# A change to a kernel

A Trainium2 kernel in raw Bass. Each change is traced through the code before it is run; then its result is given, and at the end why.

## The inputs

From the reference program:

~~~python
D_MODEL = 1024
BATCH = 1
SEQ = 512
DEPTH = 2
EPS = 1e-6
MLSTM_HEADS = 4
MLSTM_HEAD_DIM = 128
MLSTM_WIDTH = MLSTM_HEADS * MLSTM_HEAD_DIM
MLSTM_CHUNK = 128
CONV_GROUPS = 4
CONV_CH = D_MODEL // 2
CONV_K = 3
IN0_WIDTH = 4 * MLSTM_WIDTH + 2 * MLSTM_HEADS + 3 * CONV_CH
MIX0_WIDTH = MLSTM_WIDTH + CONV_CH
SB_HEADS = 16
SB_HEAD_DIM = D_MODEL // SB_HEADS
SB_BLOCK = 128
PEER_HEADS = 8
PEER_NKEYS = 128
PEER_EXPERTS = PEER_NKEYS * PEER_NKEYS
PEER_QDIM = 256
PEER_HALF = PEER_QDIM // 2
PEER_TOPK = 16
PEER_TOKEN_BLOCK = 128
kernel_name = "hybrid_mlstm_conv_stickbreak_peer"
_drawn_inputs = setup_inputs
def setup_inputs(seed: int = 0) -> dict:
    key = jax.random.key(seed)
    ks = iter(jax.random.split(key, 40))
    nrm = lambda shape, s: jax.random.normal(next(ks), shape, jnp.float32) * s
    gain = lambda n: 1.0 + 0.02 * jax.random.normal(next(ks), (n,), jnp.float32)
    D = D_MODEL
    inp = {}
    inp["x"] = nrm((BATCH, SEQ, D), 1.0)
    inp["c"] = nrm((BATCH, D), 1.0)
    inp["l0_ada_w"] = nrm((D, 6 * D), 0.2 * D ** -0.5)
    inp["l0_ada_b"] = nrm((6 * D,), 0.01)
    inp["l0_norm_mix"] = gain(D)
    inp["l0_w_in"] = nrm((D, IN0_WIDTH), D ** -0.5)
    inp["l0_b_igate"] = nrm((MLSTM_HEADS,), 0.5)
    inp["l0_b_fgate"] = jnp.linspace(3.0, 6.0, MLSTM_HEADS, dtype=jnp.float32) + nrm((MLSTM_HEADS,), 0.1)
    inp["l0_conv_w"] = nrm((CONV_K, CONV_CH), CONV_K ** -0.5)
    inp["l0_mlstm_norm"] = gain(MLSTM_WIDTH)
    inp["l0_w_out"] = nrm((MIX0_WIDTH, D), MIX0_WIDTH ** -0.5)
    inp["l0_norm_ffn"] = gain(D)
    inp["l0_peer_wq"] = nrm((D, PEER_HEADS * PEER_QDIM), D ** -0.5)
    inp["l0_peer_k1"] = nrm((PEER_NKEYS, PEER_HALF), PEER_HALF ** -0.5)
    inp["l0_peer_k2"] = nrm((PEER_NKEYS, PEER_HALF), PEER_HALF ** -0.5)
    inp["l0_peer_u"] = nrm((PEER_EXPERTS, D), D ** -0.5)
    inp["l0_peer_v"] = nrm((PEER_EXPERTS, D), PEER_HEADS ** -0.5)
    inp["l1_ada_w"] = nrm((D, 6 * D), 0.2 * D ** -0.5)
    inp["l1_ada_b"] = nrm((6 * D,), 0.01)
    inp["l1_norm_mix"] = gain(D)
    inp["l1_w_qkv"] = nrm((D, 3 * D), D ** -0.5)
    inp["l1_q_norm"] = gain(SB_HEAD_DIM)
    inp["l1_k_norm"] = gain(SB_HEAD_DIM)
    inp["l1_w_out"] = nrm((D, D), D ** -0.5)
    inp["l1_norm_ffn"] = gain(D)
    inp["l1_peer_wq"] = nrm((D, PEER_HEADS * PEER_QDIM), D ** -0.5)
    inp["l1_peer_k1"] = nrm((PEER_NKEYS, PEER_HALF), PEER_HALF ** -0.5)
    inp["l1_peer_k2"] = nrm((PEER_NKEYS, PEER_HALF), PEER_HALF ** -0.5)
    inp["l1_peer_u"] = nrm((PEER_EXPERTS, D), D ** -0.5)
    inp["l1_peer_v"] = nrm((PEER_EXPERTS, D), PEER_HEADS ** -0.5)
    return inp
def setup_inputs(seed=0):
    import zlib
    import numpy as np
    out = dict(_drawn_inputs(seed))
    spreads = {}
    factors = {'l0_b_igate': 43.312,
     'l0_mlstm_norm': 2.868,
     'l1_ada_b': 2.75,
     'l1_norm_mix': 3.281,
     'l1_q_norm': 6.577,
     'l1_k_norm': 6.454,
     'l1_norm_ffn': 10.156}
    for name, (base, spread) in spreads.items():
        noise = np.random.default_rng([zlib.crc32(name.encode()), seed]).standard_normal(out[name].shape)
        drawn = base * np.exp(spread * noise) if base else spread * noise
        out[name] = __import__('jax').numpy.asarray(drawn.astype(out[name].dtype))
    for name, factor in factors.items():
        out[name] = (out[name] * factor).astype(out[name].dtype)
    return out
~~~

## The kernel

This version passes the check below. Parts that the changes do not touch are left out, as marked.

~~~python
from contextlib import ExitStack
import concourse.bass as bass
from concourse import mybir
F32 = mybir.dt.float32
F32R = mybir.dt.float32r
BF16 = mybir.dt.bfloat16
U32 = mybir.dt.uint32
ALU = mybir.AluOpType
ACT = mybir.ActivationFunctionType
AX_X = mybir.AxisListType.X
ds = bass.ds
P = 128
SEQ = 512
D = 1024
DC = D // P
EPS = 1e-6
CH = SEQ // P
HEADS = 4
SB_HEADS = 16
HD = D // SB_HEADS
PH = 8
TOPK = 16
NKEYS = 128
V_AHEAD = 3
KEPT = 4
A_RING = 8
UNIT = 4
U_EARLY = 26
QUAD = 4
FETCHED = P
DENSE_T = SEQ - FETCHED
DENSE_C = DENSE_T // P
PICKS = PH * TOPK
U_ROWS, V_ROWS = 4, 4
QUADS = DENSE_T // QUAD
QUAD_FROM = U_EARLY * DC + 12
LOW_AHEAD = 2
BATCH = 48
PIECES = 4
NBATCH = DENSE_T // BATCH
BATCH_QUADS = BATCH // QUAD
def quad_step(q):
# ... lines 43 to 48 stand in the diff
    if n < ROWS_FROM:
        return range(0)
    return range(min(PICKS, 5 * (n - ROWS_FROM) // 4), min(PICKS, 5 * (n - ROWS_FROM + 1) // 4))
U_DOTS = max(rows_of(n).stop for n in range(U_EARLY, NKEYS))
Z_AT = PICKS - U_DOTS + 2
LOWEST = -3.0e38
PAIRS = ((0, 1, 16), (1, 3, 8), (3, 7, 4), (7, 15, 2), (15, 16, 1))
N_PAIRS = sum((end - first) * w for first, end, w in PAIRS)
PAIR_FROM = [sum((min(a, end) - min(a, first)) * w for first, end, w in PAIRS) for a in range(TOPK)]
MASKED = -1.0e30
HEADS_FROM = 13
ADA_FROM = 6
NO_SIGN = 0x7FFFFFFF
N_IN = 29
N_OUT = DC
N_WQ = 2 * PH
N_DENSE = 2 * NKEYS
N_QKV = 3 * DC
IN0 = 0
OUT0 = IN0 + N_IN
WQ0 = OUT0 + N_OUT
DENSE0 = WQ0 + N_WQ
QKV1 = DENSE0 + N_DENSE
OUT1 = QKV1 + N_QKV
WQ1 = OUT1 + N_OUT
DENSE1 = WQ1 + N_WQ
N_TILES = DENSE1 + N_DENSE
WQ = (WQ0, WQ1)
DENSE = (DENSE0, DENSE1)
OUTP = (OUT0, OUT1)
RING = 4
LEAD = 3
ADA = 6 * DC
def evacuators():
    dense = "a" * NKEYS + "n" * (NKEYS - DC) + "d" * DC
    layer = "d" * N_OUT + "a" * N_WQ + dense
    return "a" * N_IN + layer + "a" * N_QKV + layer
COUNTS = {"scores": N_WQ, "sc": N_WQ, "ranked": N_WQ, "gate_arg": 1, "gate_exp": 1, "ex": 3, "ex_tp": 3,
          "exT": 5, "hot": QUADS, "one": QUADS, "one_lo": QUADS, "gate_lo": 1, "g_mm": QUADS, "g_hi": QUADS, "g_out": QUADS, "stored0": 16 * PIECES * ((NBATCH + 1) // 2), "stored1": 16 * PIECES * (NBATCH // 2), "picked": 2,
          "h_rows": 1, "h_copied": 1, "v_row": 16 * PICKS // V_ROWS, "dotted": PICKS, "z_gel": 2,
          "added": PICKS, "acc": DENSE_C - 1, "y_rows": 2 * DENSE_C, "turned": DC,
          "gel_stored": 16 * (NKEYS // 4 - 1), "unit0": 16 * NKEYS // UNIT - 16, "unit1": 16 * NKEYS // UNIT, "product": NKEYS, "a_hi": NKEYS,
          "acted": NKEYS}
NORMS = ("n0", "f0", "n1", "f1")
NORM_COUNTS = {"sq": DC, "acc": DC, "sum": 1, "var": 1, "std": 1, "diag": 2, "rstd": 1, "y": DC, "hi": DC, "lo": DC}
SHIFT = {"n0": (0, 0), "f0": (0, 3 * DC), "n1": (1, 0), "f1": (1, 3 * DC)}
def counted(layer):
    return {name: n * layer for name, n in COUNTS.items()}
def normed(tag, name):
    return NORMS.index(tag) * NORM_COUNTS[name]
OUT_DOTS, V_DOTS, QKV_DOTS = 6, 18, 12
V_COL = OUT_DOTS
QKV_COL = V_COL + V_DOTS
OUT1_COL = QKV_COL + QKV_DOTS
N_ADA = 10 * DC
ADA_SPARE = 4
EVAC = evacuators()
assert len(EVAC) == N_TILES
def emptied(kind, t):
    return EVAC[:t + 1].count(kind)
def build(nc, stream, x_t, c, ada, ada_b, gains, gate_b, conv_w, mnorm, keys, qk_norm, u0, v0, u1, v1, out_t):
    ctx = ExitStack()
    base = -(-nc.sbuf_base // 64) * 64
    limit = nc.sbuf_usable_end
    place = [base]
    def sb(name, shape, dt=F32):
        size = mybir.dt.size(dt)
        for n in shape[1:]:
            size *= n
        t = nc.alloc_sbuf_tensor_at(name, shape, dt, offset=place[0])
        place[0] += -(-size // 64) * 64
        assert place[0] <= limit, (name, place[0], limit)
        return t
    ident = sb("ident", [P, P])
    identb = sb("identb", [P, P], BF16)
    ones = sb("ones", [P, P])
    mean = sb("mean", [P, 1])
    ones_r = sb("ones_r", [P, P], F32R)
    root_mean = sb("root_mean", [P, CH])
    halfones = sb("halfones", [P, P])
# ... lines 129 to 148 left out
    raw = sb("raw", [P, RING, D])
# ... lines 150 to 225 left out
    i16f = sb("i16f", [P, CH * PH, 2, TOPK])
    topv = sb("topv", [P, CH, PH, TOPK])
    topi = sb("topi", [P, CH, PH, TOPK], U32)
    ex = sb("ex", [P, 3, CH, PH, TOPK])
    red = sb("red", [P, CH, PH])
    ranked_end = place[0]
    place[0] = arena + N_WQ * SEQ * 4
    pos = sb("pos", [P, 2, CH * PH * TOPK], U32)
    fifteen = sb("fifteen", [P, CH * PH * TOPK], U32)
    i16d = sb("i16d", [P, CH * PH, 2, TOPK])
    place[0] = ranked_end
    assert place[0] <= limit - 4 * SEQ * 4
    place[0] = arena
    stage = sb("stage", [P, 2, NKEYS, BATCH])
    exT = sb("exT", [P, 2, DENSE_T])
    expert = sb("expert", [P, PICKS])
    gate_lo = sb("gate_lo", [P, DENSE_T])
    hot = sb("hot", [P, 2, 2, QUAD, NKEYS], F32R)
    gate_hi = hot[:, 0, 0].rearrange("p t e -> p (t e)")[:, 0:DENSE_T]
    place[0] = max(place[0], ranked_end)
    h_rows = sb("h_rows", [P, D])
    row_of = sb("row_of", [P, PICKS], U32)
    share = sb("share", [P, PICKS])
    z = sb("z", [P, PICKS])
    u_rows = sb("u_rows", [P, U_ROWS, D])
    assert place[0] <= limit - 4 * DENSE_T * 4 - (limit % 64)
    place[0] = arena
    y_rows = sb("y_rows", [P, DENSE_C, D])
    place[0] = hot_at
    plane = sb("plane", [P, 2, QUAD, 2, NKEYS], F32R)
    gel_at = limit - 4 * DENSE_T * 4 - (limit % 64)
    place[0] = gel_at
    gel = sb("gel", [P, 4, DENSE_T])
    place[0] = arena
    gates = sb("gates", [P, 2, NBATCH, UNIT, BATCH])
    gin = sb("gin", [P, 2, UNIT, DENSE_T])
    a_hi = sb("a_hi", [P, A_RING, DENSE_T], F32R)
    a_lo = sb("a_lo", [P, A_RING, DENSE_T], F32R)
    assert place[0] <= ranked_end
    place[0] = h_lo_at
    v_rows = sb("v_rows", [P, V_ROWS, D])
    place[0] = h_hi_at
    fetched = sb("fetched", [P, D])
    g_dram = [nc.dram_tensor(f"g_dram{l}", (NBATCH, P, NKEYS, BATCH), F32, kind="Internal").ap()
              for l in range(2)]
    gel_dram = [nc.dram_tensor(f"gel_dram{l}", (NKEYS, P, DENSE_T), F32, kind="Internal").ap() for l in range(2)]
    banks = ctx.enter_context(nc.psum_tensor("banks", [P, RING, SEQ], F32))
    bank = [banks[:, i, :] for i in range(RING)]
    gbank = [ctx.enter_context(nc.psum_tensor(f"gbank{i}", [P, QUAD, 2, NKEYS], F32)) for i in range(2)]
    misc = [gbank[i // 2][:, 2 * (i % 2):2 * (i % 2) + 2].rearrange("p t n e -> p (t n e)") for i in range(4)]
    keys_at = bank[2][:, 0:NKEYS]
    high_part = bank[2][:, NKEYS:]
    posf = gbank[1][:].rearrange("p (n t) m e -> p n (t m e)", n=2)
    sums = [[misc[2], misc[3]], [bank[2], bank[3]], [bank[0], bank[1]]]
    sems = {}
    def S(name):
        if name not in sems:
            sems[name] = ctx.enter_context(nc.semaphore(name))
        return sems[name]
    landed = [S(f"landed{i}") for i in range(RING)]
    split_hi, split_lo, tile_done = S("split_hi"), S("split_lo"), S("tile_done")
    emptied_sem = {"a": S("emptied_a"), "d": S("emptied_d")}
    def wait(eng, sem, value):
        if isinstance(value, int) and value <= 0:
            return
        eng.wait_ge(sem, value)
    def zq(h, j, n):
        b = (bank, misc)[h % 2][min(j, 2)]
        return b[:, 0:P] if j == 3 else b[:, n * P:]
    def obank(h):
        return (bank, misc)[h % 2][3]
    together = (1, 2, 4, 4)
    block = ctx.enter_context(nc.Block())
    @block.sync
    def _(sp_):
        def load(i, s):
            sp_.dma_start(raw[:, s, :], stream[ds(i * RING + s, 1), :, :].rearrange("a p n -> p (a n)")
                          ).then_inc(landed[s], 16)
        for k in range(DC):
            if k < RING:
# ... lines 306 to 319 stand in the diff
        def link(ins, n=[0]):
            n[0] += 1
            ins.then_inc(S("pool_link"), 1)
            pool.wait_ge(S("pool_link"), n[0])
        for dst, src in ((adab, ada_b), (gain, gains), (gateb, gate_b), (convw, conv_w), (mnormc, mnorm),
                         (keysT, keys), (qkn, qk_norm)):
            pool.dma_start(dst[:], src).then_inc(S("small_landed"), 16)
        for t, v in ((ident, 0.0), (identb, 0.0), (ones, 1.0), (mean, 1.0 / D), (halfones, 1.0), (negtri, -1.0),
                     (masked, MASKED), (causal, 1.0), (rowsel, 0.0)):
            last = pool.memset(t[:], v)
        link(last)
        for t in (ident, identb):
            pool.affine_select(out=t[:], in_=t[:], compare_op=ALU.not_equal, fill=1.0, base=0,
                               pattern=[[-1, P]], channel_multiplier=1)
        pool.affine_select(out=rowsel[:], in_=rowsel[:], compare_op=ALU.not_equal, fill=1.0, base=0,
                           pattern=[[-1, HEADS], [0, P]], channel_multiplier=1)
        for t in (negtri, masked):
            pool.affine_select(out=t[:], in_=t[:], compare_op=ALU.is_ge, fill=0.0, base=0,
                               pattern=[[-1, P]], channel_multiplier=1)
        pool.affine_select(out=causal[:], in_=causal[:], compare_op=ALU.is_ge, fill=0.0, base=0,
                           pattern=[[1, P]], channel_multiplier=-1)
        pool.affine_select(out=halfones[:, 0:HD], in_=halfones[:, 0:HD], compare_op=ALU.is_ge, fill=0.0,
                           base=HD - 1, pattern=[[0, HD]], channel_multiplier=-1)
        pool.affine_select(out=halfones[:, HD:], in_=halfones[:, HD:], compare_op=ALU.is_ge, fill=0.0,
                           base=-HD, pattern=[[0, HD]], channel_multiplier=1)
        pool.iota(iota[:], [[1, P]], base=0, channel_multiplier=0,
                  allow_small_or_imprecise_dtypes=True).then_inc(S("const_ready"), 1)
        def low(t, off=0):
            s = t % RING
            pool.wait_ge(split_hi, t + 1 + off)
            pool.tensor_tensor(w_lo[:, s, :], raw[:, s, :], w_hi[:, s, :].bitcast(F32),
                               ALU.subtract).then_inc(split_lo, 1)
        def lows(first, end):
            wait(pool, split_lo, first)
            rounds = (end - first) // RING
            with pool.Fori(0, rounds) as i:
                for t in range(first, first + RING):
                    low(t, i * RING)
            for t in range(first + rounds * RING, end):
                low(t)
        def u_fetch(layer, j):
            past = counted(layer)
            wait(pool, S("dotted"), past["dotted"] + j - U_ROWS + 1)
            pool.indirect_dma_start(u_rows[:, j % U_ROWS, :], None, (u0, u1)[layer],
                                    bass.IndirectOffsetOnAxis(ap=row_of[:, j:j + 1], axis=0)
                                    ).then_inc(S(f"u_row{layer}_{j % U_ROWS}"), 16)
        def v_fetch(layer, j):
            past = counted(layer)
            wait(pool, S("added"), past["added"] + j - V_ROWS + 1)
            pool.indirect_dma_start(v_rows[:, j % V_ROWS, :], None, (v0, v1)[layer],
                                    bass.IndirectOffsetOnAxis(ap=row_of[:, j:j + 1], axis=0)
                                    ).then_inc(S(f"v_row{j % V_ROWS}"), 16)
        def peer(layer):
            past = counted(layer)
            for n in range(U_EARLY, U_GATED):
                if n == U_EARLY:
                    pool.wait_ge(S("picked"), past["picked"] + 2)
                    for j in range(U_ROWS - 1):
                        u_fetch(layer, j)
                low(DENSE[layer] + n + LOW_AHEAD)
                for j in rows_of(n):
                    u_fetch(layer, j + U_ROWS - 1)
            for j in range(rows_of(U_GATED).start + U_ROWS - 1, min(PICKS, U_DOTS + U_ROWS - 1)):
                u_fetch(layer, j)
            pool.wait_ge(tile_done, DENSE[layer] + NKEYS)
            for j in range(PICKS):
                v_fetch(layer, j)
                if U_DOTS + U_ROWS - 1 + j < PICKS:
                    u_fetch(layer, U_DOTS + U_ROWS - 1 + j)
        lows(0, DENSE0 + U_EARLY + LOW_AHEAD)
        peer(0)
        lows(DENSE0 + 2 * NKEYS, DENSE1 + U_EARLY + LOW_AHEAD)
        peer(1)
    @block.scalar
    def _(act):
        def high(t, off=0):
            if t >= N_TILES:
                return
            s = t % RING
            act.wait_ge(landed[s], 16 * (t // RING + 1) + off * (16 // RING))
            wait(act, tile_done, t - RING + 1 + off)
            act.activation(w_hi[:, s, :], raw[:, s, :], ACT.Copy).then_inc(split_hi, 1)
# ... lines 402 to 412 left out
        def ada_load(n, off=0):
            wait(act, S("ada_used"), n - 1 + off)
            src = ada[ds(2 * DC + n + off, 1), :, :].rearrange("a p n -> p (a n)")
# ... lines 416 to 420 left out
        def spare_load(tile, col, first, i):
            if i >= ADA_SPARE:
                act.wait_ge(S("ada_used"), 4 * DC + col + i - ADA_SPARE + 1)
            b = (first + i) % ADA_SPARE
# ... lines 425 to 475 left out
        for m in range(N_IN):
# ... lines 477 to 485 left out
            which, k = divmod(m - 1, 4)
# ... lines 487 to 500 left out
            if HEADS_FROM <= m < N_IN - 1:
                head_work(*divmod(m - HEADS_FROM, 4))
# ... lines 503 to 520 left out
                    for i in range(ADA_SPARE):
                        spare_load(ada_out, (0, OUT1_COL)[layer], (0, OUT_DOTS + QKV_DOTS)[layer], i)
                elif layer == 0 and m == 4 or layer and m < 5:
                    for i in range(2):
                        spare_load(ada_out, (0, OUT1_COL)[layer], (0, OUT_DOTS + QKV_DOTS)[layer],
                                   ADA_SPARE + i + (2 * m - 2 if layer else 0))
        def peer(layer):
            past = counted(layer)
            norm(f"f{layer}")
            def scores_out(m):
                act.wait_ge(S("scores"), past["scores"] + m + 1)
                act.activation(sc[:, m, :, :], misc[m % 2][:].rearrange("p (c n) -> p c n", c=CH),
                               ACT.Copy).then_inc(S("sc"), 1)
            for m in range(N_WQ):
                t = WQ[layer] + m
                high(t + LEAD)
                act.wait_ge(tile_done, t + 1)
                wait(act, S("scores"), past["scores"] + m - 1)
                act.activation(qs[:, m % 2, :], bank[t % RING][:], ACT.Copy
                               ).then_inc(emptied_sem["a"], 1)
                if m:
                    scores_out(m - 1)
            scores_out(N_WQ - 1)
            t0 = DENSE[layer]
            stored = [S(f"gel_stored{s}") for s in range(4)]
            def u_tile(n, off=0, quads=()):
                t, s = t0 + n, n % 4
                high(t + LEAD, off)
                for q in quads:
                    gates_high(q)
                    if q + 2 < QUADS:
                        low_planes(q + 2)
                act.wait_ge(tile_done, t + 1 + off)
                wait(act, stored[s], past["gel_stored"] + 16 * (n // 4) + off * 4)
                act.activation(gel[:, s, :], bank[t % 2][:, 0:DENSE_T], ACT.Gelu).then_inc(emptied_sem["a"], 1)
                if n >= NKEYS - KEPT:
                    return
                act.wait_ge(emptied_sem["a"], emptied("a", t) + off)
                act.dma_start(gel_dram[layer][ds(n + off, 1)].rearrange("a p t -> p (a t)"), gel[:, s, :]
                              ).then_inc(stored[s], 16)
            for n in range(4):
                u_tile(n)
            act.wait_ge(S("h_rows"), past["h_rows"] + 1)
            for n in range(2):
                last = act.activation(h_rows[:, n * SEQ:(n + 1) * SEQ], misc[2 + n][:], ACT.Copy)
            last.then_inc(S("h_copied"), 1)
            first = 16
            with act.Fori(0, (first - 4) // 4) as i:
                for n in range(4, 8):
                    u_tile(n, i * 4)
            for n in range(first, first + 4):
                u_tile(n)
            act.wait_ge(S("gate_arg"), past["gate_arg"] + 1)
            act.activation(ex[:, 2, :, :], ex[:, 2, :, :], ACT.Exp).then_inc(S("gate_exp"), 1)
            for n in range(first + 4, U_EARLY):
                u_tile(n)
            act.wait_ge(S("ex_tp"), past["ex_tp"] + 3)
            for n in range(2):
                act.activation(exT[:, n, :], misc[n][:, 0:DENSE_T], ACT.Copy).then_inc(S("exT"), 1)
            act.activation(gate_hi, misc[2][:, 0:DENSE_T], ACT.Copy).then_inc(S("exT"), 1)
            act.activation(keys_at, iota[:], ACT.Copy).then_inc(S("exT"), 1)
            act.wait_ge(S("exT"), past["exT"] + 3)
            act.activation(high_part, gate_hi.bitcast(F32), ACT.Copy).then_inc(S("exT"), 1)
            def low_planes(q):
                if q == 0:
                    act.wait_ge(S("gate_lo"), past["gate_lo"] + 1)
                act.wait_ge(S("hot"), past["hot"] + q + 1)
                for u in range(QUAD):
                    last = act.activation(plane[:, q % 2, u, 1, :], hot[:, q % 2, 1, u, :].bitcast(F32), ACT.Copy,
                                          scale=gate_lo[:, QUAD * q + u:QUAD * q + u + 1])
                last.then_inc(S("one_lo"), 1)
            def gates_high(q):
                b, o = q // BATCH_QUADS, QUAD * (q % BATCH_QUADS)
                act.wait_ge(S("g_mm"), past["g_mm"] + q + 1)
                if b >= 2 and o == 0:
                    act.wait_ge(S(f"stored{b % 2}"), past[f"stored{b % 2}"] + 16 * PIECES * (b // 2))
                act.activation(stage[:, b % 2, :, o:o + QUAD], gbank[q % 2][:, :, 0].rearrange("p t e -> p e t"),
                               ACT.Copy).then_inc(S("g_hi"), 1)
            def store_piece(b, i):
                own = slice(i * NKEYS // PIECES, (i + 1) * NKEYS // PIECES)
# ... lines 601 to 616 stand in the diff
                act.activation(a_hi[:, n % A_RING, :], x, ACT.Copy).then_inc(S("a_hi"), 1)
            low_planes(0)
            low_planes(1)
            batch_at = {quad_step(BATCH_QUADS * b + BATCH_QUADS - 1) // DC + 1: b for b in range(NBATCH)}
            for n in range(U_EARLY, NKEYS):
                u_tile(n, quads=[q for q in range(QUADS) if quad_step(q) // DC == n])
                for i in range(PIECES):
                    if n - i in batch_at and (i == 0 or batch_at[n - i] < NBATCH - 1):
                        store_piece(batch_at[n - i], i)
# ... lines 626 to 638 stand in the diff
            for s in range(4):
                act.wait_ge(stored[s], past["gel_stored"] + 16 * (NKEYS // 4 - 1))
            def gelu_rows(n):
                own = slice(n * Z_HALF, Z_HALF if n == 0 else PICKS)
                act.wait_ge(S("dotted"), past["dotted"] + own.stop)
                act.activation(z[:, own], z[:, own], ACT.Gelu).then_inc(S("z_gel"), 1)
            for v in range(NKEYS):
                if v == 0:
                    gelu_rows(0)
                if v == Z_AT:
# ... lines 649 to 656 stand in the diff
                    v_ada_load(v // 7)
            def summed(c):
                if c < DENSE_C - 1:
                    act.wait_ge(S("acc"), past["acc"] + c + 1)
                else:
                    act.wait_ge(tile_done, t0 + 2 * NKEYS)
            for c in range(DENSE_C):
                summed(c)
                act.activation(y_rows[:, c, 0:SEQ], sums[c][0][:], ACT.Copy).then_inc(S("y_rows"), 1)
            if layer == 0:
                for k in range(DC):
                    square("n1", k, (emptied_sem["d"], emptied("d", t0 + 2 * NKEYS - DC + k)))
        projected_out(0)
        peer(0)
        norm("n1")
        def root(m):
            act.wait_ge(S("qk_var"), m + 1)
            act.activation(qrs[:], qrs[:], ACT.Sqrt).then_inc(S("qk_std"), 1)
        def v_out(k):
            act.wait_ge(S("av_tp"), k + 1)
            act.activation(av[:, :, k * P:(k + 1) * P], misc[k % 2][:].rearrange("p (c n) -> p c n", c=CH),
                           ACT.Copy).then_inc(S("av_out"), 1)
        for m in range(N_QKV):
            t = QKV1 + m
            high(t + LEAD)
            act.wait_ge(tile_done, t + 1)
            if m < 2 * DC:
                wait(act, S("qk_done"), m - 1)
                act.activation(qsq[:, m % 2, :], bank[t % RING][:], ACT.Square)
                act.activation(qf[:, m % 2, :], bank[t % RING][:], ACT.Copy
                               ).then_inc(emptied_sem["a"], 1)
            else:
                if m < 2 * DC + 2:
                    act.wait_ge(S("qk_done"), m - 1)
                wait(act, S("av_tp"), m - 2 * DC - 1)
                act.activation(qf[:, m % 2, :], bank[t % RING][:], ACT.Copy
                               ).then_inc(emptied_sem["a"], 1)
            if 1 <= m <= 2 * DC:
                root(m - 1)
            if m > 2 * DC:
                v_out(m - 2 * DC - 1)
            if 2 * DC - ADA_SPARE <= m < 2 * DC:
                spare_load(ada_mid, QKV_COL, OUT_DOTS, m - 2 * DC + ADA_SPARE)
            elif 2 * DC + 2 <= m < 2 * DC + 6:
                for i in range(2):
                    spare_load(ada_mid, QKV_COL, OUT_DOTS, ADA_SPARE + 2 * (m - 2 * DC - 2) + i)
        v_out(DC - 1)
        act.preload_act_table_set("natural_log_exp_and_others")
        act.activation(negtri_r[:], negtri[:], ACT.Copy)
        act.activation(negones_r[:], ones[:], ACT.Copy, scale=-1.0).then_inc(S("neg"), 1)
        def sticks(h):
            for j in range(CH):
                act.wait_ge(S("z_abs"), CH * h + j + 1)
                zs = sp[:, h % 2, j, j * P:]
                act.activation(zs, zs, ACT.Exp, scale=-1.0).then_inc(S("z_exp"), 1)
                act.wait_ge(S("z_exp"), CH * h + j + 1)
                act.activation(zs, zs, ACT.Ln, bias=1.0).then_inc(S("z_ln"), 1)
        def stick_highs(h):
            wait(act, S("logw"), CH * h)
            for j in range(CH):
                act.wait_ge(S("sp"), CH * h + j + 1)
                act.activation(sp_hi[:, j, j * P:], sp[:, h % 2, j, j * P:], ACT.Copy
                               ).then_inc(S("sp_hi"), 1)
        def weights(h):
            for j in range(CH):
                act.wait_ge(S("logw"), CH * h + together[j])
                wait(act, S("att_out"), h)
                act.activation(att[:, j, j * P:], zq(h, j, j), ACT.Exp).then_inc(S("att"), 1)
        def mixed(h):
            o = HD * (h % 2)
            act.wait_ge(S("att_out"), h + 1)
            act.activation(h_hi[o:o + HD, h // 2, :], obank(h)[o:o + HD, :], ACT.Copy
                           ).then_inc(S("o_hi"), 1)
        sticks(0)
        stick_highs(0)
        for h in range(SB_HEADS):
            if h + 1 < SB_HEADS:
                sticks(h + 1)
            if h:
                mixed(h - 1)
# ... lines 737 to 742 left out
        for m in range(DC):
            act.wait_ge(emptied_sem["d"], emptied("d", N_TILES - 1) - DC + m + 1)
            act.dma_start(out_t[:, m, :], xT[:, m, :]).then_inc(S("out_stored"), 16)
    @block.tensor
    def _(pe):
        def tile(t, hi, lo, off=0, ready=None, width=SEQ, more=None):
            b = bank[t % RING]
            pe.wait_ge(split_lo, t + 1 + off)
            if t >= RING:
                k = EVAC[t - RING]
                pe.wait_ge(emptied_sem[k], emptied(k, t - RING) + off)
# ... lines 754 to 767 left out
        def u_tile(t, off=0, ready=None):
            pe.wait_ge(split_lo, t + 1 + off)
            pe.wait_ge(emptied_sem["a"], emptied("a", t - 2) + off)
# ... lines 771 to 780 left out
        def v_tile(layer, v):
            t = DENSE[layer] + NKEYS + v
            past = counted(layer)
            pe.wait_ge(split_lo, t + 1)
            pe.wait_ge(S("acted"), past["acted"] + v + 1)
# ... lines 786 to 789 left out
            for c in range(DENSE_C):
                own = slice(c * P, (c + 1) * P)
                ah, al = a_hi[:, v % A_RING, own], a_lo[:, v % A_RING, own]
# ... lines 793 to 799 left out
        def turn_sums(layer):
            past = counted(layer)
            pe.wait_ge(S("added"), past["added"] + PICKS)
            pe.wait_ge(S("y_rows"), past["y_rows"] + 2 * DENSE_C)
            for k in range(DC):
                if k >= 4:
                    pe.wait_ge(emptied_sem["d"], emptied("d", DENSE[layer] + 2 * NKEYS - DC + k - 4))
                own = slice(k * P, (k + 1) * P)
                for c in range(CH):
                    rows = y_rows[:, c, own] if c < DENSE_C else fetched[:, own]
# ... lines 810 to 821 left out
        def begin(t):
            pe.wait_ge(split_lo, t + 1)
            if t >= RING:
                pe.wait_ge(emptied_sem[EVAC[t - RING]], emptied(EVAC[t - RING], t - RING))
        def highs(t, k, first):
            w = slice(k * P, (k + 1) * P)
            pe.matmul(bank[t % RING][:], w_hi[:, t % RING, w], h_hi[:, k, :], start=first, stop=False)
# ... lines 829 to 867 left out
        def head_work(h, step):
# ... lines 869 to 892 left out
            elif step == 2:
# ... lines 894 to 896 left out
                for b, vn, st, done in ((misc[1], lambda k: ones[:], P, "den"),
# ... lines 898 to 904 left out
                    last.then_inc(S(done), 1)
# ... lines 906 to 910 left out
        for m in range(N_IN):
# ... lines 912 to 936 left out
            if m >= HEADS_FROM:
                head_work(*divmod(m - HEADS_FROM, 4))
# ... lines 939 to 951 left out
        def peer(layer):
            past = counted(layer)
# ... lines 954 to 969 left out
            t0 = DENSE[layer]
# ... lines 971 to 980 left out
            with pe.Fori(0, (U_EARLY - 4) // 4) as i:
                for n in range(4, 8):
                    u_tile(t0 + n, off=i * 4)
# ... lines 984 to 1084 left out
    def _(dve):
# ... lines 1086 to 1090 left out
        def ada_dot(n, dst, off=0):
            s = n % 2
            dve.wait_ge(S(f"ada{s}"), 16 * (n // 2 + 1) + (off * 8))
# ... lines 1094 to 1103 left out
        def biased(first, end):
            return dve.tensor_tensor(mod[:, 1, first:end], mod[:, 1, first:end], adab[:, 1, first:end], ALU.add)
# ... lines 1106 to 1139 left out
        def x_update(t, m, n, off=0, width=SEQ):
            dve.wait_ge(tile_done, t + 1 + off)
            if emptied("d", t) > DC:
                dve.wait_ge(emptied_sem["d"], emptied("d", t) - DC + off)
# ... lines 1144 to 1294 left out
        for m in range(11, N_IN):
# ... lines 1296 to 1300 left out
            if m >= HEADS_FROM:
                head_work(*divmod(m - HEADS_FROM, 4))
# ... lines 1303 to 1328 left out
        def peer(layer):
            past = counted(layer)
# ... lines 1331 to 1354 left out
            def choose(h):
                at = 0
                for first, end, w in PAIRS:
                    n = end - first
                    last = dve.tensor_tensor(
                        cand[:, :, at:at + n * w].rearrange("p c (a b) -> p c a b", a=n),
                        v16[:, :, h, 0, first:end].unsqueeze(3).to_broadcast([P, CH, n, w]),
# ... lines 1362 to 1411 left out
            def low(t, off=0):
                s = t % RING
                dve.wait_ge(split_hi, t + 1 + off)
                dve.tensor_tensor(w_lo[:, s, :], raw[:, s, :], w_hi[:, s, :].bitcast(F32),
                                  ALU.subtract).then_inc(split_lo, 1)
            def one_hots(q):
                tok = slice(QUAD * q, QUAD * q + QUAD)
                full = [P, 2, QUAD, NKEYS]
                if q >= 2:
                    dve.wait_ge(S("g_mm"), past["g_mm"] + q - 1)
                dve.tensor_tensor(hot[:, q % 2], keys_at.unsqueeze(1).unsqueeze(1).to_broadcast(full),
                                  exT[:, 0:2, tok].unsqueeze(3).to_broadcast(full),
# ... lines 1424 to 1442 left out
            def add_row(j):
                if j in (0, Z_HALF):
                    own = slice(j, PICKS if j else Z_HALF)
                    dve.wait_ge(S("z_gel"), past["z_gel"] + (2 if j else 1))
                    link(dve.tensor_tensor(share[:, own], share[:, own], z[:, own], ALU.mult))
# ... lines 1448 to 1456 left out
            def product(n, off=0):
                u, j = n // UNIT, n % UNIT
                if j == 0:
                    dve.wait_ge(S(f"unit{u % 2}"), past[f"unit{u % 2}"] + 32 * (u // 2 + 1) - (0 if u % 2 else 16))
                x = gin[:, u % 2, j, :]
                if n < KEPT:
                    dve.wait_ge(emptied_sem["a"], emptied("a", DENSE[layer] + NKEYS - KEPT + n))
                    x = gel[:, n % 4, :]
                dve.tensor_tensor(x.rearrange("p (b t) -> p b t", b=NBATCH),
                                  x.rearrange("p (b t) -> p b t", b=NBATCH),
                                  gates[:, u % 2, :, j, :], ALU.mult).then_inc(S("product"), 1)
            def a_low(n, off=0):
                hi, lo = a_hi[:, n % A_RING, :], a_lo[:, n % A_RING, :]
                dve.wait_ge(S("a_hi"), past["a_hi"] + n + 1 + off)
                x = gel[:, n % 4, :] if n < KEPT else gin[:, n // UNIT % 2, n % UNIT, :]
                dve.tensor_tensor(lo, x, hi.bitcast(F32), ALU.subtract
                                  ).then_inc(S("acted"), 1)
            q = 0
            for n in range(U_EARLY, NKEYS):
                if n == U_GATED:
                    dve.wait_ge(split_lo, DENSE[layer] + U_GATED + LOW_AHEAD)
                if n >= U_GATED:
                    low(DENSE[layer] + n + LOW_AHEAD)
# ... lines 1480 to 1489 left out
            for v in range(NKEYS):
                if v + LOW_AHEAD < NKEYS:
                    low(DENSE[layer] + NKEYS + v + LOW_AHEAD)
# ... lines 1493 to 1501 left out
            def summed(c):
                if c < DENSE_C - 1:
                    dve.wait_ge(S("acc"), past["acc"] + c + 1)
                else:
                    dve.wait_ge(tile_done, DENSE[layer] + 2 * NKEYS)
# ... lines 1507 to 1509 left out
            for k in range(DC):
                t = DENSE[layer] + 2 * NKEYS - DC + k
# ... lines 1512 to 1525 left out
        for m in range(2 * DC):
# ... lines 1527 to 1531 left out
            which, k = divmod(m, DC)
# ... lines 1533 to 1576 left out
def kernel(**inputs):
# ... lines 1578 to 1583 left out
    def expert_tiles(u, v):
        ut = u.reshape(P, NKEYS, DC, P).transpose(1, 3, 2, 0).reshape(NKEYS, P, D)
        vt = np.roll(v.reshape(P, NKEYS, D).transpose(1, 0, 2), KEPT, 0)
# ... lines 1587 to 1594 left out
    stream = np.concatenate(
# ... lines 1596 to 1599 left out
    data = {
        "stream": stream,
# ... lines 1602 to 1620 left out
~~~

## The check

Each version is built for the chip and then run in the instruction-level simulator with its race detector on. The run must end, and the outputs must be finite and agree with the reference within bounds. A version can fail by a data race, a semaphore race, a deadlock, NaN or inf, wrong values, a read of memory that it has not written, or a refusal by the build. The simulator fills memory that was never written with NaN and refuses most reads of bytes that still belong to an earlier tile.

## Change 1, to the kernel above

~~~diff
--- before.py
+++ after.py
@@ -43,6 +43,7 @@
     return QUAD_FROM + 15 * q // 2
 U_GATED = quad_step(QUADS - 1) // DC + 1
 FIRST_UNIT_AT = U_GATED + 4
+UNIT_LEAD = 6
 ROWS_FROM = U_EARLY + 1
 Z_HALF = 96
 def rows_of(n):
@@ -306,14 +307,46 @@
                 load(0, k)
             sp_.dma_start(ada_first[:, k, :, :], ada[0:2 * DC].rearrange("(s k) p n -> k p s n", s=2)[k]
                           ).then_inc(S(f"ada_first{k}"), 16)
-        full = N_TILES // RING
-        with sp_.Fori(1, full) as i:
-            for s in range(RING):
-                sp_.wait_ge(split_lo, i * RING + s - RING + 1)
-                load(i, s)
-        for t in range(full * RING, N_TILES):
-            sp_.wait_ge(split_lo, t - RING + 1)
-            load(full, t - full * RING)
+        def load_after(t, off=0):
+            sp_.wait_ge(split_lo, t - RING + 1 + off)
+            sp_.dma_start(raw[:, t % RING, :], stream[ds(t + off, 1), :, :].rearrange("a p n -> p (a n)")
+                          ).then_inc(landed[t % RING], 16)
+        def loads(first, end):
+            rounds = (end - first) // RING
+            with sp_.Fori(0, rounds) as i:
+                for t in range(first, first + RING):
+                    load_after(t, i * RING)
+            for t in range(first + rounds * RING, end):
+                load_after(t)
+        def load_unit(layer, u):
+            past = counted(layer)
+            if u >= 2:
+                sp_.wait_ge(S("acted"), past["acted"] + UNIT * (u - 1))
+            own = ds((u * UNIT - KEPT) % NKEYS, UNIT)
+            sp_.dma_start(gates[:, u % 2, :, :, :], g_dram[layer].rearrange("b p e t -> p b e t")[
+                :, :, own, :]).then_inc(S(f"unit{u % 2}"), 16)
+            if u * UNIT >= KEPT:
+                if u == 2:
+                    for s in range(4):
+                        sp_.wait_ge(S(f"gel_stored{s}"), past["gel_stored"] + 16 * (NKEYS // 4 - 1))
+                sp_.dma_start(gin[:, u % 2, :, :], gel_dram[layer].rearrange("e p t -> p e t")[
+                    :, own, :]).then_inc(S(f"unit{u % 2}"), 16)
+        done = RING
+        for layer in range(2):
+            past, v0_ = counted(layer), DENSE[layer] + NKEYS
+            loads(done, DENSE[layer] + FIRST_UNIT_AT + UNIT_LEAD)
+            for s in range(2):
+                sp_.wait_ge(S(f"stored{s}"), past[f"stored{s}"] + 16 * PIECES * ((NBATCH + 1 - s) // 2))
+            for s in range(4):
+                sp_.wait_ge(S(f"gel_stored{s}"), past["gel_stored"] + 16 * (2 * UNIT // 4))
+            for u in range(2):
+                load_unit(layer, u)
+            for t in range(DENSE[layer] + FIRST_UNIT_AT + UNIT_LEAD, v0_ + NKEYS):
+                u, r = divmod(t - v0_ + 1, UNIT)
+                if r == 0 and u >= 2:
+                    load_unit(layer, u)
+                load_after(t)
+            done = v0_ + NKEYS
         sp_.wait_ge(S("out_stored"), 16 * DC)
     @block.gpsimd
     def _(pool):
@@ -601,16 +634,6 @@
                 act.wait_ge(S("g_out"), past["g_out"] + BATCH_QUADS * (b + 1))
                 act.dma_start(g_dram[layer][b][:, own].rearrange("p e t -> p (e t)"),
                               stage[:, b % 2, own, :].rearrange("p e t -> p (e t)")).then_inc(S(f"stored{b % 2}"), 16)
-            def load_unit(u, off=0):
-                if not isinstance(off, int) or u >= 2:
-                    act.wait_ge(S("acted"), past["acted"] + UNIT * (u - 1) + off * UNIT)
-                b = u % 2
-                own = ds((u * UNIT - KEPT) % NKEYS, UNIT)
-                act.dma_start(gates[:, b, :, :, :], g_dram[layer].rearrange("b p e t -> p b e t")[
-                    :, :, own, :]).then_inc(S(f"unit{b}"), 16)
-                if u * UNIT >= KEPT:
-                    act.dma_start(gin[:, b, :, :], gel_dram[layer].rearrange("e p t -> p e t")[
-                        :, own, :]).then_inc(S(f"unit{b}"), 16)
             def a_high(n, off=0):
                 x = gel[:, n % 4, :] if n < KEPT else gin[:, n // UNIT % 2, n % UNIT, :]
                 act.wait_ge(S("product"), past["product"] + n + 1 + off)
@@ -626,13 +649,6 @@
                 if batch_at.get(n) == NBATCH - 1:
                     for i in range(1, PIECES):
                         store_piece(NBATCH - 1, i)
-                if n == FIRST_UNIT_AT:
-                    for s in range(2):
-                        act.wait_ge(S(f"stored{s}"), past[f"stored{s}"] + 16 * PIECES * ((NBATCH + 1 - s) // 2))
-                    for s in range(4):
-                        act.wait_ge(stored[s], past["gel_stored"] + 16 * (2 * UNIT // 4))
-                    for u in range(2):
-                        load_unit(u)
                 m = n - NKEYS + V_AHEAD
                 if m >= 0:
                     a_high(m)
@@ -649,8 +665,6 @@
                     gelu_rows(1)
                 high(t0 + NKEYS + v + LEAD)
                 n = v + V_AHEAD
-                if n % UNIT == 0 and n // UNIT + 1 < NKEYS // UNIT:
-                    load_unit(n // UNIT + 1)
                 if n < NKEYS:
                     a_high(n)
                 if layer == 0 and v % 7 == 0 and v // 7 < V_DOTS:
~~~

### Trace

1. The diff, in order.
 - Constants: `UNIT_LEAD = 6` is new.
 - `block.sync`: one `Fori` over rounds becomes `load_after` and `loads`. `raw[:, t % RING]`, `landed`, `split_lo` are touched.
 - `block.sync`: new `load_unit(layer, u)`. It touches `gates`, `gin`, `g_dram`, `gel_dram`, `unit0/1`, `acted`, `gel_stored0..3`.
 - `block.sync`: new per-layer driver, with waits on `stored0/1` and `gel_stored`.
 - `block.scalar`: `load_unit`, its call with waits at `n == FIRST_UNIT_AT`, and its call in the V loop are removed.

2. Constants. `QUADS` = 384/4 = 96. `QUAD_FROM` = 26*8+12 = 220. `quad_step(95)` = 220+712 = 932, and 932//8 = 116, so `U_GATED` = 117 and `FIRST_UNIT_AT` = 121. The first section of loads ends before DENSE+127. DENSE0 = 29+8+16 = 53, QKV1 = 309, DENSE1 = 357, N_TILES = 613.

3. Is every tile loaded once, in its slot? Layer 0: `loads(4, 180)`, 44 rounds exactly, then 180..308; `done` = 309. Layer 1: `loads(309, 484)`, 175 tiles, 43 rounds up to 480, and 481..483 single; then 484..612. No gap. In the `Fori`, `off` is a multiple of 4, so `t % RING` stays right: trip 0 has t=309, slot 1; trip 42 has tile 477, slot 1. The scalar side waits `16 * (t // RING + 1)` on `landed[s]`, the count of loads in that slot including the four initial ones. `split_lo >= t-3` means that tile t-4 has been split, so the slot's readers are finished and the previous load on that semaphore has landed. Closed.

4. Can `gates` and `gin` land on live bytes? From `arena`: `gates` 2*8*4*48*4 = 12288 bytes, `gin` 12288, `a_hi` 12288, `a_lo` 12288; together 49152. `stage` is 2*128*48*4 = 49152 bytes from the same place. The overlay is exactly `stage`. Its last reader is the store DMA. The sync queue waits `stored{s}` for `16 * PIECES * 4` = 256 above `past`, which is every increment of the layer (4 batches of 4 pieces each). Several pieces may be in flight on one semaphore, but the wait is for the full total, so the Trainium skill's warning about early increments from a later DMA does not apply. Each store itself waited `g_out`. The DMA may start earlier than the scalar queue's n=121, but never before that total. `exT`, `hot`, `expert`, `gate_lo` lie above the 49152 bytes.

5. Is the DRAM data there? Unit 0 reads only `gates`, rows 124..127; unit 1 reads rows 0..3 of both. All of `g_dram` is stored by the waits of step 4. For `gel_dram` rows 0..3 the wait is 16*(8//4) = 32 per slot, planes 0..7. Could a later store's engines fill up that 32? `u_tile` waits `stored[s] >= 16*(n//4)` before rewriting slot s, so one store per slot semaphore is in flight. The wait is exact. From u=2 on, rows 4.. are read; there the queue waits `16*31` = 496 on all four, the whole count for planes 0..123. Later units follow in the same queue. Closed.

6. Are the slots reused safely, and do the unit counts match? Unit u waits `acted >= 4(u-1)`: u=2 waits 4, planes 0..3 of unit 0; u=31 waits 120, planes through unit 29. `a_low` is the last reader of `gin`, and it increments `acted`; `a_hi`, which it waits on, covers the scalar read, and the vector product precedes it. `unit0` gets 16 at u=0 and 32 afterwards: u=2 totals 48 = 32*2-16, as `product` waits. `unit1` gets 32 at u=1. The layer ends at 496 and 512, as in `COUNTS`. Unit u+2 is issued only after the vector engine has met unit u's full value, so no two units share a semaphore in flight; the two DMAs of one unit are waited for by their sum.

7. Are all units issued? The trip `t` runs from v0-1 (DENSE+127) to v0+127. At t=v0-1, divmod(0,4) gives u=0, excluded by `u >= 2`; t=v0+3 gives u=1, excluded. t=v0+7 gives u=2, and t=v0+123 gives u=31. The next would be t=v0+127, divmod(128,4), u=32, r=0. Does that call `load_unit(layer, 32)`?

8. It would, by the text: `range(..., v0_ + NKEYS)` includes t = v0+127, and t - v0 + 1 = 128, so r == 0 and u = 32 >= 2. The removed code had the guard `n // UNIT + 1 < NKEYS // UNIT`; the new one has none. So a 33rd unit is loaded: `own` = (128-4)%128 = 124..127. It waits `acted >= 4*31` = 124, then writes `gates[:, 0]`, then `gin[:, 0]` from `gel_dram` rows 124..127.

9. What does the extra unit do? The wait of 124 is met: planes up to 123 need tiles up to v0+123, which are loaded. So it is no deadlock. Rows 124..127 of `gel_dram` are never written: `u_tile` returns at `n >= NKEYS - KEPT`, before the store. Those DRAM bytes are NaN or unwritten in the simulator, and the DMA reads them. The `g_dram` rows are written.

10. Further effects of unit 32. It adds 32 to `unit0` in layer 0, so `unit0` ends at 528, while `past["unit0"]` is 496. In layer 1 the first product waits 496+16 = 512, which the stray increments already pass. Nothing waits for the stray DMA on `unit0` in layer 0 either, and `y_rows` (12288 bytes from `arena`) overlays `gates`; but the scalar copies into `y_rows` come behind the scalar wait on `landed` for tile v0+127, which the same queue loads after the stray DMA on the same 16 engines. The surplus on `unit0` lies behind the read.

11. Which is met first? The stray DMA is issued late in layer 0's V loop. Its `gin` half reads unwritten DRAM as soon as it runs, on every schedule. The writes of `y_rows` come later. The stray `gates` half is issued after `acted` 124, while products of unit 31 use slot 1, so it disturbs no live plane.

12. Do the remaining waits close? The sync queue stalls before DENSE+127, which the scalar queue first needs at n=124; the last pieces are stored at n=117, needing tile DENSE+120. No cycle. The scalar queue loses its `acted` wait; `a_hi` reuse stays covered by `high`, which waits `tile_done` past plane n-4, against a ring of 8.

13. Forecast: the missing upper bound on `u` issues unit 32 in each layer. The certain first fault is its read of `gel_dram` rows 124..127, never written. The surplus on `unit0` is the rival if the check does not object to an unwritten DRAM source in a copy.

Verdict before the run: it reads memory that it has not written, or goes out of bounds (chance of passing: 4 in 100).

### Result

The version produced NaN or inf.

~~~text
NonfiniteError: gel_dram0 has 196608 nan elements, 100%
~~~

## Trying a fix

Steps 8 and 9 found it: `divmod(128, 4)` lets `u = 32` through `u >= 2`. The message's 196608 is 4 * 128 * 384, rows 124..127 of `gel_dram0`, hence 100% NaN. A repair must restore the bound `NKEYS // UNIT`; storing those rows would leave step 10's surplus.

~~~diff
--- before.py
+++ after.py
@@ -344,5 +344,5 @@
             for t in range(DENSE[layer] + FIRST_UNIT_AT + UNIT_LEAD, v0_ + NKEYS):
                 u, r = divmod(t - v0_ + 1, UNIT)
-                if r == 0 and u >= 2:
+                if r == 0 and 2 <= u < NKEYS // UNIT:
                     load_unit(layer, u)
                 load_after(t)
~~~

Units 2 to 31 are still issued and unit 32 is not, in either layer, so `unit0` ends at 496 and no stray write meets `y_rows`. A hidden deadlock is the main risk: unit u waits `acted` 4(u-1) with tiles through v0+4u-2 loaded, which covers plane 4u-5. The scalar queue's lost `stored` waits remain behind `product`, which waits `unit0`. Left-out vector lines leave a small doubt. Chance of passing: 91 in 100.

The patched version passed the check.

The run confirms that with the bound restored the whole program passes the check; the patched version was not run on a chip. The patch cures the fault: unit 32 is no longer issued in either layer, while units 0 to 31 stay on the sync queue as the change intended. It gives up nothing and adds no wait. The range of `t` cannot be cut short instead, since its last trip still has to load the final tile. The forecast's deadlock did not show.

## Why change 1 failed

The rule comes from the code: 128/4 = 32 units, numbered 0..31. The removed guard `n // UNIT + 1 < NKEYS // UNIT` kept the index inside them when it was derived from `v`.

The NaN values themselves are read by no product. After the surplus on `unit0`, unit 0's increment in layer 1 brings it to 544, exactly what the first product of unit 2 waits for, so that wait no longer shows unit 2 landed. That consequence was not run.

The trace in hindsight. Steps 7 to 9 decided it, and they hold. The result settles step 13's doubt whether the check objects to an unwritten DRAM source in a copy: it does. It leaves open the second fault of step 10, the surplus of 32 on `unit0`; no run showed it by itself. Step 6's "The layer ends at 496 and 512, as in `COUNTS`" counts only units 0 to 31 and is false of the version as run: `unit0` gets 528 in layer 0, as step 10 says. "Nothing waits for the stray DMA" in step 10 rests partly on left-out vector and tensor lines.

To carry over. When a prefetch loop moves to another queue and its unit index is derived anew from a tile counter, evaluate the last trip by hand and check that the old upper guard survives. Then compare each semaphore's total over the layer with the constant that the next layer adds as its `past`.
